# A change to a kernel

A Trainium2 kernel in Tile. Each change is traced through the code before it is run; then its result is given, and at the end why.

## The inputs

From the reference program:

~~~python
D_MODEL = 1024
BATCH = 1
SEQ = 512
DEPTH = 2
DEC_BATCH = 1
DEC_SEQ = 32
PAST_LEN = 128
CHUNK = 64
Q_BLOCK = 128
EPS = 1e-6
MLA_HEADS = 8
MLA_Q_RANK = 384
MLA_KV_RANK = 256
MLA_NOPE = 128
MLA_ROPE = 64
MLA_V = 128
ROPE_BASE = 10000.0
HG_HEADS = 4
HG_DK = 128
HG_DV = 128
FFN_DIM = 2816
CONV_W = 3
MLA_QK = MLA_NOPE + MLA_ROPE
MLA_VW = MLA_HEADS * MLA_V
HG_KW = HG_HEADS * HG_DK
HG_VW = HG_HEADS * HG_DV
IN_SPLITS = (MLA_Q_RANK, MLA_KV_RANK, MLA_ROPE, HG_KW, HG_KW, HG_VW, HG_VW, D_MODEL, D_MODEL)
IN_COLS = sum(IN_SPLITS)
IN_OFFSETS = tuple(int(o) for o in np.cumsum(IN_SPLITS)[:-1])
kernel_name = 'hybrid_mla_hgrn2_convffn_stream'
_drawn_inputs = setup_inputs
def setup_inputs(seed: int = 0) -> dict:
    key = jax.random.key(seed)
    ks = jax.random.split(key, 24)
    nrm = jax.random.normal
    f32 = jnp.float32
    def w(k, shape, fan_in):
        return nrm(k, shape, f32) * fan_in ** -0.5
    def gain(k, shape):
        return 1.0 + 0.02 * nrm(k, shape, f32)
    return {
        'x_prompt': nrm(ks[0], (BATCH, SEQ, D_MODEL), f32),
        'x_sample': nrm(ks[1], (DEC_BATCH, DEC_SEQ, D_MODEL), f32),
        'cache_mla_latent': nrm(ks[2], (DEPTH, DEC_BATCH, PAST_LEN, MLA_KV_RANK), f32),
        'cache_mla_krope': nrm(ks[3], (DEPTH, DEC_BATCH, PAST_LEN, MLA_ROPE), f32),
        'state_hgrn': 0.3 * nrm(ks[4], (DEPTH, DEC_BATCH, HG_HEADS, HG_DK, HG_DV), f32),
        'state_ffn_conv': nrm(ks[5], (DEPTH, DEC_BATCH, CONV_W - 1, FFN_DIM), f32),
        'norm_mix': gain(ks[6], (DEPTH, D_MODEL)),
        'w_in': w(ks[7], (DEPTH, D_MODEL, IN_COLS), D_MODEL),
        'q_norm': gain(ks[8], (DEPTH, MLA_Q_RANK)),
        'w_uq': w(ks[9], (DEPTH, MLA_Q_RANK, MLA_HEADS * MLA_QK), MLA_Q_RANK),
        'kv_norm': gain(ks[10], (DEPTH, MLA_KV_RANK)),
        'w_ukv': w(ks[11], (DEPTH, MLA_KV_RANK, MLA_HEADS * (MLA_NOPE + MLA_V)), MLA_KV_RANK),
        'lb_logits': 0.5 * nrm(ks[12], (DEPTH, HG_KW), f32),
        'hgrn_norm': gain(ks[13], (DEPTH, HG_DV)),
        'w_proj_a': w(ks[14], (DEPTH, MLA_VW, D_MODEL), MLA_VW),
        'w_proj_b': w(ks[15], (DEPTH, HG_VW, D_MODEL), HG_VW),
        'w_out': w(ks[16], (DEPTH, D_MODEL, D_MODEL), D_MODEL),
        'norm_ffn': gain(ks[17], (DEPTH, D_MODEL)),
        'w_up': w(ks[18], (DEPTH, D_MODEL, 2 * FFN_DIM), D_MODEL),
        'conv_w': w(ks[19], (DEPTH, CONV_W, FFN_DIM), CONV_W),
        'conv_b': 0.02 * nrm(ks[20], (DEPTH, FFN_DIM), f32),
        'w_down': w(ks[21], (DEPTH, FFN_DIM, D_MODEL), FFN_DIM),
        'norm_final': gain(ks[22], (D_MODEL,)),
    }
def setup_inputs(seed=0):
    import zlib
    import numpy as np
    out = dict(_drawn_inputs(seed))
    spreads = {}
    factors = {'state_hgrn': 3.43,
     'q_norm': 8.0,
     'kv_norm': 2.712,
     'hgrn_norm': 5.485,
     'conv_b': 3.739,
     'norm_final': 2.83}
    for name, (base, spread) in spreads.items():
        noise = np.random.default_rng([zlib.crc32(name.encode()), seed]).standard_normal(out[name].shape)
        drawn = base * np.exp(spread * noise) if base else spread * noise
        out[name] = __import__('jax').numpy.asarray(drawn.astype(out[name].dtype))
    for name, factor in factors.items():
        out[name] = (out[name] * factor).astype(out[name].dtype)
    return out
~~~

## The kernel

This version passes the check below. Parts that the changes do not touch are left out, as marked.

~~~python
from contextlib import ExitStack
import numpy as np
import concourse.bass as bass
import concourse.tile as tile
from concourse import mybir
from concourse._compat import with_exitstack
F32 = mybir.dt.float32
F32R = mybir.dt.float32r
U8 = mybir.dt.uint8
AF = mybir.ActivationFunctionType
ALU = mybir.AluOpType
AX = mybir.AxisListType
PSUM = bass.MemoryType.PSUM
DRAM = bass.MemoryType.DRAM
P = 128
L = 2
D = 1024
ND = D // P
SP = 512
SS = 32
T = SP + SS
TH = T // 2
PAST = 128
KW = SP + PAST + SS
KH = KW // 2
LW = 768
HEADS = 8
QR_K = 3
KV_K = 2
HG = 4
FF = 2816
NF = FF // P
NFH = NF // 2
EPS = 1e-6
ATT_SCALE = 1.0 / float(np.sqrt(192.0))
HG_SCALE = 128.0 ** -0.5
NEG = -1e30
U_HF, U_HQ, U_HI, U_HG, U_CQ, U_CKV, U_KR, U_GA, U_GB = 0, 4, 8, 12, 16, 19, 21, 22, 30
NU_IN = 38
V_MIX, V_FFN, V_Q, V_KV, V_HN, V_CW, V_CB, V_END = 0, 8, 16, 19, 21, 22, 88, 110
# ... lines 41 to 53 stand in the diff
    ps_l = ec(tc.tile_pool(name="ps_l", bufs=2, space=PSUM))
    ps_s = ec(tc.tile_pool(name="ps_s", bufs=4, space=PSUM))
    vec = const.tile([P, NV], F32, name="vec")
    nc.sync.dma_start(vec, io["vec"])
    ident = const.tile([P, P], F32, name="ident")
    nc.sync.dma_start(ident, io["ident"])
    cos = const.tile([P, T], F32, name="cos")
    sin = const.tile([P, T], F32, name="sin")
    masks = const.tile([P, 8, P], U8, name="masks")
    ones = const.tile([P, P], F32, name="ones")
    nc.vector.memset(ones, 1.0)
    eps = const.tile([P, 1], F32, name="eps")
    nc.vector.memset(eps, EPS)
    def bt(name, dtype=F32R):
        return blk.tile([P, T], dtype, tag="b", name=name)
    def tt(name, dtype=F32):
        return tmp.tile([P, T], dtype, tag="t", name=name)
    def lin_ps(name):
        return ps_l.tile([P, 2, 512], F32, tag="l", name=name)
    def s_ps(name):
        return ps_s.tile([P, 512], F32, tag="s", name=name)
    def split(hi, lo, src):
        nc.scalar.copy(hi, src)
        nc.vector.tensor_sub(lo, src, hi)
    def load_w(src, nk, m, name):
        raw = wts.tile([P, 1024], F32, tag="raw", name=f"raw_{name}", bufs=3)
        hi = wts.tile([P, 1024], F32R, tag="whi", name=f"whi_{name}", bufs=2)
        lo = wts.tile([P, 1024], F32R, tag="wlo", name=f"wlo_{name}", bufs=2)
        n = nk * m
        nc.sync.dma_start(raw[:, :n], src)
        split(hi[:, :n], lo[:, :n], raw[:, :n])
# ... lines 85 to 91 stand in the diff
        for k in range(nk):
            steps += [(ws[k][0], xs[k][0]), (ws[k][1], xs[k][0]), (ws[k][0], xs[k][1])]
        for i, (w, x) in enumerate(steps):
            for t in range(2):
                nc.tensor.matmul(
# ... lines 97 to 111 stand in the diff
    class Norm:
        def __init__(self, name):
            self.name, self.total = name, None
        def add(self, x):
            if self.total is None:
# ... lines 117 to 123 stand in the diff
        norm.add(x)
        hi, lo = bt(f"hhi_{name}"), bt(f"hlo_{name}")
        g = vec[:, gcol:gcol + 1]
        nc.scalar.activation(hi, x, AF.Copy, scale=g)
        nc.vector.scalar_tensor_tensor(lo, x, g, hi, op0=ALU.mult, op1=ALU.subtract)
        return hi, lo
# ... lines 130 to 136 stand in the diff
        mf = tmp.tile([P, 4, P], F32, tag="t", name=f"maskf{i}")
        nc.sync.dma_start(mf, io["masks"][:, 4 * i:4 * i + 4, :])
        nc.gpsimd.tensor_copy(masks[:, 4 * i:4 * i + 4, :], mf)
    nc.sync.dma_start(cos, io["cos"])
    nc.sync.dma_start(sin, io["sin"])
    lbs, omls = [], []
    lg = [vec[:, V_LB + l * HG:V_LB + (l + 1) * HG] for l in range(L)]
    def st(name):
        return const.tile([P, HG], F32, name=name)
    mx = st("lb_mx")
    nc.vector.tensor_max(mx, lg[0], lg[1])
    es = []
    for l in range(L):
        e = st(f"lb_e{l}")
        nc.vector.tensor_sub(e, lg[l], mx)
        nc.scalar.activation(e, e, AF.Exp)
        es.append(e)
# ... lines 154 to 157 left out
    for l in range(L):
        nc.vector.tensor_mul(es[l], es[l], sm)
        if cum is None:
            cum = es[0]
        else:
            c2 = st(f"lb_c{l}")
            nc.vector.tensor_add(c2, cum, es[l])
            cum = c2
        lb, oml = st(f"lb_{l}"), st(f"oml_{l}")
        nc.vector.tensor_sub(lb, cum, es[0])
        nc.vector.tensor_scalar(oml, lb, -1.0, 1.0, op0=ALU.mult, op1=ALU.add)
        lbs.append(lb)
        omls.append(oml)
    xsrc = [io["x"][:, j, :] for j in range(ND)]
    for l in range(L):
# ... lines 173 to 186 stand in the diff
            lat = [(mp.tile([P, LW], F32R, name=f"lath{l}_{i}"), mp.tile([P, LW], F32R, name=f"latl{l}_{i}")) for i in range(KV_K)]
            krh = mp.tile([P, KW], F32R, name=f"krh{l}")
            krl = mp.tile([64, KW], F32R, name=f"krl{l}")
            gates = dram.tile([2 * ND, P, T], F32, name=f"gates{l}")
            ob = []
            with ExitStack() as hs:
                hp = hs.enter_context(tc.tile_pool(name=f"hg{l}", bufs=2))
                h1 = hs.enter_context(tc.tile_pool(name=f"hgo{l}", bufs=1))
                sA = h1.tile([P, P], F32, name=f"sA{l}")
                nc.gpsimd.memset(sA, 0.0)
# ... lines 197 to 203 stand in the diff
                Sn = h1.tile([P, HG, P], F32, name=f"Sn{l}")
                At = [h1.tile([P, 4, P], F32, name=f"At{l}_{i}") for i in range(2)]
# ... lines 206 to 211 stand in the diff
                        ps = s_ps(f"A_{name}_{mi}")
                        for c in range(nch):
                            s = slice(c * P, (c + 1) * P)
                            nc.tensor.matmul(ps[:, s], kk[:, s], qq[:, s], start=True, stop=True)
                        mk = masks[:, mi:mi + 1, :].to_broadcast([P, nch, P])
                        nc.vector.copy_predicated(
                            A.rearrange("p (c t) -> p c t", c=nch), mk,
# ... lines 219 to 224 stand in the diff
                        nb = ntok // (2 * m)
                        Fv = F.rearrange("p (b a) -> p b a", a=2)
                        Qv = Q.rearrange("p (b a m) -> p b a m", a=2, m=m)[:, :, 1, :]
                        Kv = K.rearrange("p (b a m) -> p b a m", a=2, m=m)[:, :, 0, :]
                        nc.vector.tensor_mul(Qv, Qv, Fv[:, :, 0:1].to_broadcast([P, nb, m]))
                        nc.vector.tensor_mul(Kv, Kv, Fv[:, :, 1:2].to_broadcast([P, nb, m]))
                        F2 = FL[:, off:off + nb]
# ... lines 232 to 356 stand in the diff
                    nc.sync.dma_start(lr[:, SP:SP + PAST], io["c_lat"][l, :, i, :])
                    nc.gpsimd.memset(lr[:, KW:LW], 0.0)
                    nc.vector.scalar_tensor_tensor(lr[:, 0:SP], zs[i][:, 0:SP], g(V_KV + i), rc[:, 0:SP], op0=ALU.mult, op1=ALU.mult)
                    nc.vector.scalar_tensor_tensor(lr[:, SP + PAST:KW], zs[i][:, SP:T], g(V_KV + i), rc[:, SP:T], op0=ALU.mult, op1=ALU.mult)
# ... lines 361 to 414 stand in the diff
                        parts.append((hi, lo))
                    order = [parts[0][0], parts[1][0], parts[0][1], parts[1][1]]
                    for i in range(4):
                        t = bt(f"qr{l}_{4 * hq + i}")
# ... lines 419 to 446 stand in the diff
                            i = 0
                            for k in range(KV_K):
                                for w, x in ((0, 0), (1, 0), (0, 1)):
# ... lines 450 to 456 stand in the diff
                        for i, (a, b) in enumerate(rows):
# ... lines 458 to 464 stand in the diff
                        ptl = ap.tile([P, 4, 2 * P], F32R, tag="ptl", name=f"ptl{nm}_{half}")
                        nc.gpsimd.memset(pth[:, nkb - 1, 0:P].bitcast(F32), 0.0)
# ... lines 467 to 480 stand in the diff
                            last = kp == nkb // 2 - 1
                            for a in range(2):
                                kb = 2 * kp + a
                                for qi in range(2):
                                    if last and a == 1 and qi == 0:
                                        continue
                                    nc.tensor.transpose(pw[:, a, qi * P:(qi + 1) * P], pr[qi][:, kb * P:(kb + 1) * P], ident)
                            if last:
                                for a in range(2):
# ... lines 490 to 512 stand in the diff
                    sph = ap.tile([P, 2 * SS], F32R, tag="sph", name=f"sph{nm}")
# ... lines 514 to 519 stand in the diff
                        for v, p in ((vh, sph), (vl, sph), (vh, spl)):
                            nc.tensor.matmul(
                                ps[:, 0:SS], v[0:rr, 4 + a, vo:vo + P], p[0:rr, a * SS:(a + 1) * SS],
                                start=(i == 0), stop=(i == 5),
# ... lines 524 to 529 stand in the diff
            nc.sync.dma_start(sg, gates[j])
            nc.sync.dma_start(mb, gates[ND + j])
            ws = load_w(io["w_pa"][l, j], ND, P, f"pa{l}_{j}")
            ps = linear(ws, oa, TH, f"ps_pa{l}_{j}")
            nc.vector.tensor_mul(two(sg), ps, two(sg))
            nc.gpsimd.tensor_add(sg, sg, mb)
            hi, lo = bt(f"mh{l}_{j}"), bt(f"ml{l}_{j}")
            split(hi, lo, sg)
            mix.append((hi, lo))
        norm = Norm(f"f{l}")
        x1 = dram.tile([ND, P, T], F32, name=f"x1_{l}")
        h2 = []
        for j in range(ND):
            x = tt(f"xo{l}_{j}")
            nc.sync.dma_start(x, xsrc[j])
            ws = load_w(io["w_o"][l, j], ND, P, f"wo{l}_{j}")
            ps = linear(ws, mix, TH, f"ps_o{l}_{j}")
            nc.vector.tensor_add(two(x), ps, two(x))
            nc.sync.dma_start(x1[j], x)
            h2.append(prep(x, vb + V_FFN + j, norm, f"f{l}_{j}"))
        h = h2
        with ExitStack() as fs:
            fp = fs.enter_context(tc.tile_pool(name=f"ffn{l}", bufs=2))
            f1 = fs.enter_context(tc.tile_pool(name=f"ffn1{l}", bufs=1))
# ... lines 554 to 560 stand in the diff
            norm = Norm(f"n{l}")
            hn = []
            yt = []
            for fh in range(2):
                inter = []
                for fi in range(NFH):
# ... lines 567 to 572 stand in the diff
                    nc.vector.tensor_mul(ae[:, 2:2 + TH], ps[:, 0, :], r[:, 0:TH])
                    nc.vector.tensor_mul(ae[:, 2 + TH:2 + SP], ps[:, 1, 0:SP - TH], r[:, TH:SP])
                    nc.vector.tensor_mul(ae[:, SP + 4:SP + 4 + SS], ps[:, 1, SP - TH:TH], r[:, SP:T])
                    nc.gpsimd.tensor_copy(co[:, fb, 0:2], ae[:, SP:SP + 2])
                    nc.gpsimd.tensor_copy(co[:, fb, 2:4], ae[:, SP + SS + 2:SP + SS + 4])
# ... lines 578 to 580 left out
                    nc.scalar.activation(y, ae[:, 2:2 + N], AF.Identity, scale=cw(2), bias=g(V_CB + fb))
                    nc.vector.scalar_tensor_tensor(y, ae[:, 1:1 + N], cw(1), y, op0=ALU.mult, op1=ALU.add)
                    nc.vector.scalar_tensor_tensor(y, ae[:, 0:N], cw(0), y, op0=ALU.mult, op1=ALU.add)
                    nc.scalar.activation(y, y, AF.Gelu_apprx_tanh)
                    gr = fp.tile([P, T], F32, tag="gr", name=f"gr{nm}")
                    nc.gpsimd.tensor_mul(gr[:, 0:SP], y[:, 0:SP], r[:, 0:SP])
                    nc.gpsimd.tensor_mul(gr[:, SP:T], y[:, SP + 2:T + 2], r[:, SP:T])
                    ps = linear(load_w(io["w_up"][l, NF + fb], ND, P, f"uv{nm}"), h, TH, f"ps_uv{nm}")
                    nc.vector.tensor_mul(two(gr), ps, two(gr))
                    hi = f1.tile([P, T], F32R, tag=f"ih{fi}", name=f"ih{nm}")
                    lo = f1.tile([P, T], F32R, tag=f"il{fi}", name=f"il{nm}")
                    split(hi, lo, gr)
                    inter.append((hi, lo))
                for j in range(ND):
# ... lines 595 to 597 left out
                    src = io["w_dn"][l, fh, j]
                    ws = load_w(src[:, 0:6 * P], 6, P, f"da{nm}") + load_w(src[:, 6 * P:NFH * P], NFH - 6, P, f"db{nm}")
# ... lines 600 to 619 left out
_OUTS = {
# ... lines 621 to 627 left out
    l, k, _ = w.shape
# ... lines 629 to 633 left out
def _constants():
    half = 32
# ... lines 636 to 638 left out
    cos = np.tile(np.cos(ang).astype(np.float32), (4, 1))
    sin = np.tile(np.sin(ang).astype(np.float32), (4, 1))
# ... lines 641 to 647 left out
def _inputs(a):
    ar = np.arange
    o = np.cumsum([0, 384, 256, 64, 512, 512, 512, 512, 1024, 1024])
    cq, ckv, krr, hq, hf, hi, hg, ga, gb = (ar(o[i], o[i + 1]) for i in range(9))
# ... lines 652 to 682 left out
def kernel(**inputs):
# ... lines 684 to 686 left out
    arrays, io = {}, {}
    for name, v in _inputs({k: np.asarray(v) for k, v in inputs.items()}).items():
        arrays[f"in_{name}"] = v
        io[name] = nc.dram_tensor(f"in_{name}", v.shape, mybir.dt.from_np(v.dtype), kind="ExternalInput").ap()
    for name, shape in _OUTS.items():
        io[name] = nc.dram_tensor(f"out_{name}", shape, F32, kind="ExternalOutput").ap()
# ... lines 693 to 695 left out
    y, lat, kr, hg, cv = (np.asarray(r[f"out_{n}"]) for n in _OUTS)
    y = y.transpose(2, 1, 0).reshape(T, D)
    lat = lat.transpose(0, 3, 2, 1).reshape(L, T, 256)
    kr = kr.transpose(0, 2, 1)
    hg = hg.transpose(1, 0, 3, 2, 4)
# ... lines 701 to 707 left out
~~~

## The check

Each version is built for the chip and then run in the instruction-level simulator with its race detector on. The run must end, and the outputs must be finite and agree with the reference within bounds. A version can fail by a data race, a semaphore race, a deadlock, NaN or inf, wrong values, a read of memory that it has not written, or a refusal by the build. The simulator fills memory that was never written with NaN and refuses most reads of bytes that still belong to an earlier tile. Tile gives a tile its slot at its first write; tiles of one tag take their slots in the order in which the code first writes them, while other ready work may be reordered; a deadlock over slots is found when the kernel is built.

## Change 1, to the kernel above

~~~diff
--- before.py
+++ after.py
@@ -41,13 +41,28 @@
 V_FINAL = 2 * V_END
 V_LB = V_FINAL + 8
 NV = V_LB + 2 * HG
+class Side:
+    def __init__(self):
+        self.queue, self.busy = [], False
+    def add(self, work):
+        self.queue.append(work)
+    def step(self):
+        if self.busy or not self.queue:
+            return
+        self.busy = True
+        if next(self.queue[0], self) is self:
+            self.queue.pop(0)
+        self.busy = False
+    def finish(self):
+        while self.queue:
+            self.step()
 @with_exitstack
 def trunk(ctx, tc, io):
     nc = tc.nc
     ec = ctx.enter_context
     const = ec(tc.tile_pool(name="const", bufs=1))
     wts = ec(tc.tile_pool(name="wts", bufs=2))
-    blk = ec(tc.tile_pool(name="blk", bufs=38))
+    blk = ec(tc.tile_pool(name="blk", bufs=35))
     tmp = ec(tc.tile_pool(name="tmp", bufs=4))
     small = ec(tc.tile_pool(name="small", bufs=1))
     dram = ec(tc.tile_pool(name="dram", bufs=1, space=DRAM))
@@ -85,7 +100,8 @@
         return [(hi[:, k * m:(k + 1) * m], lo[:, k * m:(k + 1) * m]) for k in range(nk)]
     def halves(ps, n):
         return ps[:, :, 0:n]
-    def linear(ws, xs, n, name):
+    side = Side()
+    def linear(ws, xs, n, name, every=6):
         ps = lin_ps(name)
         nk = len(xs)
         steps = []
@@ -97,15 +113,18 @@
                     ps[:, t, 0:n], w, x[:, t * n:(t + 1) * n],
                     start=(i == 0), stop=(i == len(steps) - 1),
                 )
+            if i % every == every - 1:
+                side.step()
         return halves(ps, n)
     def two(x, n=TH):
         return x.rearrange("p (a b) -> p a b", a=2)
     def rstd(total, dim, name):
-        ps = lin_ps(f"pn_{name}")
+        s = tmp.tile([P, T], F32, tag="sd", name=f"sd_{name}", bufs=1)
         for t in range(2):
-            nc.tensor.matmul(ps[:, t, 0:TH], ones, total[:, t * TH:(t + 1) * TH], start=True, stop=True)
-        s = tt(f"sd_{name}")
-        nc.scalar.activation(two(s), halves(ps, TH), AF.Sqrt, bias=eps, scale=1.0 / dim)
+            ps = s_ps(f"pn_{name}_{t}")
+            h = slice(t * TH, (t + 1) * TH)
+            nc.tensor.matmul(ps[:, 0:TH], ones, total[:, h], start=True, stop=True)
+            nc.scalar.activation(s[:, h], ps[:, 0:TH], AF.Sqrt, bias=eps, scale=1.0 / dim)
         r = tmp.tile([P, T], F32, tag="r", name=f"r_{name}", bufs=2)
         nc.vector.reciprocal(r, s)
         return r
@@ -117,7 +136,7 @@
                 self.total = tmp.tile([P, T], F32, tag="ss", name=f"ss_{self.name}", bufs=2)
                 nc.scalar.activation(self.total, x, AF.Square)
             else:
-                sq = tt(f"sq_{self.name}")
+                sq = tmp.tile([P, T], F32, tag="sq", name=f"sq_{self.name}", bufs=1)
                 nc.scalar.activation(sq, x, AF.Square)
                 nc.gpsimd.tensor_add(self.total, self.total, sq)
     def prep(x, gcol, norm, name):
@@ -130,7 +149,7 @@
     norm = Norm("in")
     h = []
     for j in range(ND):
-        x = tt(f"x_{j}")
+        x = bt(f"x_{j}", F32)
         nc.sync.dma_start(x, io["x"][:, j, :])
         h.append(prep(x, V_MIX + j, norm, f"in{j}"))
     for i in range(2):
@@ -173,14 +192,17 @@
         vb = l * V_END
         def g(col, n=1):
             return vec[:, vb + col:vb + col + n]
-        r = rstd(norm.total, float(D), f"m{l}")
-        def unit(u, name):
-            ws = load_w(io["w_in"][l, u], ND, P, f"{name}{l}")
-            return linear(ws, h, TH, f"ps_{name}{l}")
+        r = None
         def scaled(ps, name, out=None):
+            nonlocal r
+            if r is None:
+                r = rstd(norm.total, float(D), f"m{l}")
             z = out if out is not None else tt(name)
             nc.vector.tensor_mul(two(z), ps, two(r))
             return z
+        def unit(u, name, out=None):
+            ws = load_w(io["w_in"][l, u], ND, P, f"{name}{l}")
+            return scaled(linear(ws, h, TH, f"ps_{name}{l}"), f"z_{name}{l}", out)
         with ExitStack() as mixer:
             mp = mixer.enter_context(tc.tile_pool(name=f"mix{l}", bufs=1))
             cqn = []
@@ -197,7 +219,7 @@
                 sq0 = h1.tile([P, HG, SS], F32, name=f"sq0{l}")
                 sQ = h1.tile([P, HG, SS], F32, name=f"sQ{l}")
                 sK = h1.tile([P, HG, SS], F32, name=f"sK{l}")
-                sF = h1.tile([P, HG, 2 * SS], F32, name=f"sF{l}")
+                sF = h1.tile([P, HG, SS], F32, name=f"sF{l}")
                 sV = h1.tile([P, HG, SS], F32, name=f"sV{l}")
                 S0 = h1.tile([P, HG, P], F32, name=f"S0{l}")
                 nc.sync.dma_start(S0, io["state"][l])
@@ -206,6 +228,7 @@
                 for a in At:
                     nc.gpsimd.memset(a, 0.0)
                 swish, osb = [], []
+                fends = {}
                 def levels(q0, Q, K, F1, FL, A, ntok, top, name):
                     nch = ntok // P
                     def products(kk, qq, mi):
@@ -219,6 +242,7 @@
                             ps[:, :ntok].rearrange("p (c t) -> p c t", c=nch),
                         )
                     products(K, q0, 7)
+                    yield
                     m, F, off, mi = 1, F1, 0, 0
                     while True:
                         products(K, Q, mi)
@@ -232,125 +256,170 @@
                         nc.vector.tensor_mul(F2, Fv[:, :, 0], Fv[:, :, 1])
                         off += nb
                         F, m, mi = F2, 2 * m, mi + 1
+                        yield
                         if m == top:
-                            return F
+                            fends[name] = F
+                            return
+                def scan(hh, q0, Q, K, f, vt):
+                    nm = f"{l}_{hh}"
+                    A = At[hh % 2].rearrange("p c t -> p (c t)")
+                    FL = hp.tile([P, SP], F32, tag="FL", name=f"FL{nm}")
+                    yield from levels(q0[:, :SP], Q[:, :SP], K[:, :SP], f[:, :SP], FL, A, SP, P, nm)
+                    Fend = fends[nm]
+                    pk = s_ps(f"pk{nm}")
+                    for c in range(4):
+                        nc.tensor.transpose(pk[:, c * P:(c + 1) * P], K[:, c * P:(c + 1) * P], ident)
+                    kt = hp.tile([P, SP], F32, tag="kt", name=f"kt{nm}")
+                    nc.scalar.copy(kt, pk)
+                    yield
+                    po = s_ps(f"po{nm}")
+                    pS = s_ps(f"pS{nm}")
+                    for c in range(4):
+                        s = slice(c * P, (c + 1) * P)
+                        nc.tensor.matmul(pS[:, s], kt[:, s], vt[:, s], start=True, stop=True)
+                    Ss = [None]
+                    for c in range(4):
+                        s = slice(c * P, (c + 1) * P)
+                        S2 = hp.tile([P, P], F32, tag="S", name=f"S{nm}_{c}", bufs=4)
+                        if c == 0:
+                            nc.scalar.copy(S2, pS[:, s])
+                        else:
+                            nc.vector.scalar_tensor_tensor(S2, Ss[-1], Fend[:, c:c + 1], pS[:, s], op0=ALU.mult, op1=ALU.add)
+                        Ss.append(S2)
+                    nc.sync.dma_start(io["hgrn"][l, 0, :, hh, :], Ss[-1])
+                    yield
+                    for c in range(4):
+                        s = slice(c * P, (c + 1) * P)
+                        nc.tensor.matmul(po[:, s], vt[:, s], A[:, s], start=True, stop=(c == 0))
+                        if c:
+                            nc.tensor.matmul(po[:, s], Ss[c], Q[:, s], start=False, stop=True)
+                        if c == 1:
+                            yield
+                    o = bt(f"o{nm}", F32)
+                    nc.scalar.copy(o[:, :SP], po)
+                    osb.append(o)
+                    yield
+                def scan_sample():
+                    flat = lambda x: x.rearrange("p h t -> p (h t)")
+                    sFL = h1.tile([P, P], F32, name=f"sFL{l}")
+                    yield from levels(flat(sq0), flat(sQ), flat(sK), flat(sF), sFL, sA, P, SS, f"s{l}")
+                    Fend = fends[f"s{l}"]
+                    pv = s_ps(f"spv{l}")
+                    nc.tensor.transpose(pv[:, 0:P], flat(sV), ident)
+                    nc.tensor.transpose(pv[:, P:2 * P], flat(sK), ident)
+                    svk = h1.tile([P, 2 * P], F32, name=f"svk{l}")
+                    nc.scalar.copy(svk, pv[:, :2 * P])
+                    sKb = h1.tile([P, HG, P], F32, name=f"sKb{l}")
+                    nc.gpsimd.memset(sKb, 0.0)
+                    for hh in range(HG):
+                        s = slice(hh * SS, (hh + 1) * SS)
+                        nc.gpsimd.tensor_copy(sKb[s, hh, :], svk[s, P:2 * P])
+                    yield
+                    po = s_ps(f"spo{l}")
+                    nc.tensor.matmul(po[:, :P], svk[:, 0:P], sA, start=True, stop=False)
+                    for hh in range(HG):
+                        s = slice(hh * SS, (hh + 1) * SS)
+                        nc.tensor.matmul(po[:, s], S0[:, hh, :], sQ[:, hh, :], start=False, stop=(hh == HG - 1))
+                    for hh in range(HG):
+                        nc.scalar.copy(osb[hh][:, SP:T], po[:, hh * SS:(hh + 1) * SS])
+                    yield
+                    pS = s_ps(f"spS{l}")
+                    for hh in range(HG):
+                        nc.tensor.matmul(pS[:, hh * P:(hh + 1) * P], sKb[:, hh, :], svk[:, 0:P], start=True, stop=True)
+                    for hh in range(HG):
+                        nc.vector.scalar_tensor_tensor(
+                            Sn[:, hh, :], S0[:, hh, :], Fend[:, hh:hh + 1], pS[:, hh * P:(hh + 1) * P],
+                            op0=ALU.mult, op1=ALU.add,
+                        )
+                    nc.sync.dma_start(io["hgrn"][l, 1], Sn)
+                    yield
+                def gated_norm():
+                    for hh in range(HG):
+                        nm = f"{l}_{hh}"
+                        o = osb[hh]
+                        sq = hp.tile([P, T], F32, tag="f", name=f"osq{nm}")
+                        nc.scalar.activation(sq, o, AF.Square)
+                        ro = rstd(sq, 128.0, f"o{nm}")
+                        nc.vector.scalar_tensor_tensor(o, o, g(V_HN), ro, op0=ALU.mult, op1=ALU.mult)
+                        nc.gpsimd.tensor_mul(o, o, swish[hh])
+                        hi, lo = bt(f"obh{nm}"), bt(f"obl{nm}")
+                        split(hi, lo, o)
+                        ob.append((hi, lo))
+                        yield
                 for hh in range(HG):
                     nm = f"{l}_{hh}"
-                    z = scaled(unit(U_HF + hh, f"hf{hh}_"), f"zf{nm}")
+                    z = unit(U_HF + hh, f"hf{hh}_")
                     f = hp.tile([P, T], F32, tag="f", name=f"f{nm}")
                     nc.scalar.activation(f, z, AF.Sigmoid)
                     nc.vector.tensor_scalar(f, f, omls[l][:, hh:hh + 1], lbs[l][:, hh:hh + 1], op0=ALU.mult, op1=ALU.add)
                     K = hp.tile([P, T], F32, tag="K", name=f"K{nm}")
                     nc.vector.tensor_scalar(K, f, -1.0, 1.0, op0=ALU.mult, op1=ALU.add)
-                    z = scaled(unit(U_HQ + hh, f"hq{hh}_"), f"zq{nm}")
+                    z = unit(U_HQ + hh, f"hq{hh}_")
                     q0 = hp.tile([P, T], F32, tag="q0", name=f"q0{nm}")
                     nc.scalar.activation(q0, z, AF.Sigmoid)
                     nc.vector.scalar_tensor_tensor(q0, z, HG_SCALE, q0, op0=ALU.mult, op1=ALU.mult)
                     Q = hp.tile([P, T], F32, tag="Q", name=f"Q{nm}")
                     nc.vector.tensor_mul(Q, q0, f)
-                    zi = scaled(unit(U_HI + hh, f"hi{hh}_"), f"zi{nm}")
+                    zi = unit(U_HI + hh, f"hi{hh}_")
                     nc.gpsimd.tensor_copy(sq0[:, hh, :], q0[:, SP:T])
                     nc.gpsimd.tensor_copy(sQ[:, hh, :], Q[:, SP:T])
                     nc.gpsimd.tensor_copy(sK[:, hh, :], K[:, SP:T])
-                    nc.gpsimd.tensor_copy(sF[:, hh, 0:SS], f[:, SP:T])
+                    nc.gpsimd.tensor_copy(sF[:, hh, :], f[:, SP:T])
                     nc.gpsimd.tensor_copy(sV[:, hh, :], zi[:, SP:T])
                     pv = s_ps(f"pv{nm}")
                     for c in range(4):
                         nc.tensor.transpose(pv[:, c * P:(c + 1) * P], zi[:, c * P:(c + 1) * P], ident)
                     vt = hp.tile([P, SP], F32, tag="vt", name=f"vt{nm}")
                     nc.scalar.copy(vt, pv)
-                    z = scaled(unit(U_HG + hh, f"hg{hh}_"), f"zg{nm}")
+                    z = unit(U_HG + hh, f"hg{hh}_")
                     sw = bt(f"sw{nm}", F32)
                     nc.scalar.activation(sw, z, AF.Sigmoid)
                     nc.gpsimd.tensor_mul(sw, sw, z)
                     swish.append(sw)
-                    A = At[hh % 2].rearrange("p c t -> p (c t)")
-                    FL = hp.tile([P, SP], F32, tag="FL", name=f"FL{nm}")
-                    Fend = levels(q0[:, :SP], Q[:, :SP], K[:, :SP], f[:, :SP], FL, A, SP, P, nm)
-                    pk = s_ps(f"pk{nm}")
-                    for c in range(4):
-                        nc.tensor.transpose(pk[:, c * P:(c + 1) * P], K[:, c * P:(c + 1) * P], ident)
-                    kt = hp.tile([P, SP], F32, tag="kt", name=f"kt{nm}")
-                    nc.scalar.copy(kt, pk)
-                    po = s_ps(f"po{nm}")
-                    S = None
-                    for c in range(4):
-                        s = slice(c * P, (c + 1) * P)
-                        nc.tensor.matmul(po[:, s], vt[:, s], A[:, s], start=True, stop=(c == 0))
-                        if c:
-                            nc.tensor.matmul(po[:, s], S, Q[:, s], start=False, stop=True)
-                        pS = s_ps(f"pS{nm}_{c}")
-                        nc.tensor.matmul(pS[:, :P], kt[:, s], vt[:, s], start=True, stop=True)
-                        S2 = hp.tile([P, P], F32, tag="S", name=f"S{nm}_{c}")
-                        if c == 0:
-                            nc.scalar.copy(S2, pS[:, :P])
-                        else:
-                            nc.vector.scalar_tensor_tensor(S2, S, Fend[:, c:c + 1], pS[:, :P], op0=ALU.mult, op1=ALU.add)
-                        S = S2
-                    nc.sync.dma_start(io["hgrn"][l, 0, :, hh, :], S)
-                    o = bt(f"o{nm}", F32)
-                    nc.scalar.copy(o[:, :SP], po)
-                    osb.append(o)
-                flat = lambda x: x.rearrange("p h t -> p (h t)")
-                sFf = h1.tile([P, P], F32, name=f"sFf{l}")
-                nc.gpsimd.tensor_copy(sFf.rearrange("p (h t) -> p h t", h=HG), sF[:, :, 0:SS])
-                sFL = h1.tile([P, P], F32, name=f"sFL{l}")
-                Fend = levels(flat(sq0), flat(sQ), flat(sK), sFf, sFL, sA, P, SS, f"s{l}")
-                pv = s_ps(f"spv{l}")
-                nc.tensor.transpose(pv[:, 0:P], flat(sV), ident)
-                nc.tensor.transpose(pv[:, P:2 * P], flat(sK), ident)
-                svk = h1.tile([P, 2 * P], F32, name=f"svk{l}")
-                nc.scalar.copy(svk, pv[:, :2 * P])
-                sKb = h1.tile([P, HG, P], F32, name=f"sKb{l}")
-                nc.gpsimd.memset(sKb, 0.0)
-                for hh in range(HG):
-                    s = slice(hh * SS, (hh + 1) * SS)
-                    nc.gpsimd.tensor_copy(sKb[s, hh, :], svk[s, P:2 * P])
-                po = s_ps(f"spo{l}")
-                nc.tensor.matmul(po[:, :P], svk[:, 0:P], sA, start=True, stop=False)
-                for hh in range(HG):
-                    s = slice(hh * SS, (hh + 1) * SS)
-                    nc.tensor.matmul(po[:, s], S0[:, hh, :], sQ[:, hh, :], start=False, stop=(hh == HG - 1))
-                pS = s_ps(f"spS{l}")
-                for hh in range(HG):
-                    nc.tensor.matmul(pS[:, hh * P:(hh + 1) * P], sKb[:, hh, :], svk[:, 0:P], start=True, stop=True)
-                for hh in range(HG):
-                    nc.vector.scalar_tensor_tensor(
-                        Sn[:, hh, :], S0[:, hh, :], Fend[:, hh:hh + 1], pS[:, hh * P:(hh + 1) * P],
-                        op0=ALU.mult, op1=ALU.add,
-                    )
-                nc.sync.dma_start(io["hgrn"][l, 1], Sn)
-                for hh in range(HG):
-                    nm = f"{l}_{hh}"
-                    o = osb[hh]
-                    nc.scalar.copy(o[:, SP:T], po[:, hh * SS:(hh + 1) * SS])
-                    sq = tt(f"osq{nm}")
-                    nc.scalar.activation(sq, o, AF.Square)
-                    ro = rstd(sq, 128.0, f"o{nm}")
-                    nc.vector.scalar_tensor_tensor(o, o, g(V_HN), ro, op0=ALU.mult, op1=ALU.mult)
-                    nc.gpsimd.tensor_mul(o, o, swish[hh])
-                    hi, lo = bt(f"obh{nm}"), bt(f"obl{nm}")
-                    split(hi, lo, o)
-                    ob.append((hi, lo))
+                    side.add(scan(hh, q0, Q, K, f, vt))
+                side.add(scan_sample())
+                side.add(gated_norm())
                 n = Norm(f"cq{l}")
                 zs = []
                 for i in range(QR_K):
-                    z = bt(f"zc{l}_{i}", F32)
-                    scaled(unit(U_CQ + i, f"cq{i}_"), None, z)
+                    z = unit(U_CQ + i, f"cq{i}_", bt(f"zc{l}_{i}", F32))
                     n.add(z)
                     zs.append(z)
+                z = unit(U_KR, "kr_")
                 rc = rstd(n.total, 384.0, f"cq{l}")
                 for i in range(QR_K):
                     nc.vector.scalar_tensor_tensor(zs[i], zs[i], g(V_Q + i), rc, op0=ALU.mult, op1=ALU.mult)
                     cqn.append((bt(f"cqh{l}_{i}"), bt(f"cql{l}_{i}")))
                     split(*cqn[i], zs[i])
+                zsw = tt(f"zks{l}")
+                for q in range(4):
+                    src, dst = z[(q ^ 1) * 32:(q ^ 1) * 32 + 32, :], zsw[q * 32:q * 32 + 32, :]
+                    if q % 2 == 0:
+                        nc.vector.tensor_scalar_mul(dst, src, -1.0)
+                    else:
+                        nc.vector.tensor_copy(dst, src)
+                kr = h1.tile([P, KW], F32, name=f"kr{l}")
+                nc.sync.dma_start(kr[0:64, SP:SP + PAST], io["c_kr"][l])
+                nc.sync.dma_start(kr[64:128, SP:SP + PAST], io["c_kr"][l])
+                nc.vector.tensor_mul(z, z, cos)
+                nc.vector.tensor_mul(zsw, zsw, sin)
+                nc.vector.tensor_add(kr[:, 0:SP], z[:, 0:SP], zsw[:, 0:SP])
+                nc.vector.tensor_add(kr[:, SP + PAST:KW], z[:, SP:T], zsw[:, SP:T])
+                nc.sync.dma_start(io["krope"][l, :, 0:SP], kr[0:64, 0:SP])
+                nc.sync.dma_start(io["krope"][l, :, SP:T], kr[0:64, SP + PAST:KW])
+                nc.scalar.copy(krh, kr)
+                nc.vector.tensor_sub(krl, kr[0:64, :], krh[0:64, :])
                 n = Norm(f"ckv{l}")
                 zs = []
                 for i in range(KV_K):
-                    z = tt(f"zv{l}_{i}")
-                    scaled(unit(U_CKV + i, f"ckv{i}_"), None, z)
+                    z = unit(U_CKV + i, f"ckv{i}_", bt(f"zv{l}_{i}", F32))
                     n.add(z)
                     zs.append(z)
+                def gate(u, i):
+                    z = unit(u, f"gate{i}_")
+                    nc.scalar.activation(z, z, AF.Sigmoid)
+                    nc.sync.dma_start(gates[i], z)
+                gate(U_GA, 0)
                 rc = rstd(n.total, 256.0, f"ckv{l}")
                 for i in range(KV_K):
                     lr = h1.tile([P, LW], F32, tag="lr", name=f"lr{l}_{i}")
@@ -361,54 +430,21 @@
                     nc.sync.dma_start(io["lat"][l, :, i, 0:SP], lr[:, 0:SP])
                     nc.sync.dma_start(io["lat"][l, :, i, SP:T], lr[:, SP + PAST:KW])
                     split(*lat[i], lr)
-                z = tt(f"zkr{l}")
-                scaled(unit(U_KR, "kr_"), None, z)
-                zsw = tt(f"zks{l}")
-                for q in range(4):
-                    src, dst = z[(q ^ 1) * 32:(q ^ 1) * 32 + 32, :], zsw[q * 32:q * 32 + 32, :]
-                    if q % 2 == 0:
-                        nc.vector.tensor_scalar_mul(dst, src, -1.0)
-                    else:
-                        nc.vector.tensor_copy(dst, src)
-                kr = mp.tile([P, KW], F32, name=f"kr{l}")
-                nc.sync.dma_start(kr[0:64, SP:SP + PAST], io["c_kr"][l])
-                nc.sync.dma_start(kr[64:128, SP:SP + PAST], io["c_kr"][l])
-                nc.vector.tensor_mul(z, z, cos)
-                nc.vector.tensor_mul(zsw, zsw, sin)
-                nc.vector.tensor_add(kr[:, 0:SP], z[:, 0:SP], zsw[:, 0:SP])
-                nc.vector.tensor_add(kr[:, SP + PAST:KW], z[:, SP:T], zsw[:, SP:T])
-                nc.sync.dma_start(io["krope"][l, :, 0:SP], kr[0:64, 0:SP])
-                nc.sync.dma_start(io["krope"][l, :, SP:T], kr[0:64, SP + PAST:KW])
-                nc.scalar.copy(krh, kr)
-                nc.vector.tensor_sub(krl, kr[0:64, :], krh[0:64, :])
-                for j in range(ND):
-                    z = scaled(unit(U_GA + j, f"ga{j}_"), f"zga{l}_{j}")
-                    nc.scalar.activation(z, z, AF.Sigmoid)
-                    nc.sync.dma_start(gates[j], z)
-                for j in range(ND):
-                    z = scaled(unit(U_GB + j, f"gb{j}_"), f"zgb{l}_{j}")
-                    nc.scalar.activation(z, z, AF.Sigmoid)
-                    ws = load_w(io["w_pb"][l, j], HG, P, f"pb{l}_{j}")
-                    ps = linear(ws, ob, TH, f"ps_pb{l}_{j}")
-                    nc.vector.tensor_mul(two(z), ps, two(z))
-                    nc.sync.dma_start(gates[ND + j], z)
+                for j in range(1, 2 * ND):
+                    gate(U_GA + j, j)
+                side.finish()
             oa = []
             with ExitStack() as asx:
                 ap = asx.enter_context(tc.tile_pool(name=f"att{l}", bufs=2))
-                a1 = asx.enter_context(tc.tile_pool(name=f"att1{l}", bufs=1))
-                qr = {}
+                qr, qn, kn, vn = {}, {}, {}, {}
                 def rope_q(hq):
                     ps1 = linear(load_w(io["w_uq"][l, HEADS + hq], QR_K, P, f"uq1{l}_{hq}"), cqn, TH, f"ps_q1{l}_{hq}")
-                    q1 = tt(f"q1{l}_{hq}")
-                    nc.scalar.copy(two(q1), ps1)
                     ps2 = linear(load_w(io["w_uq"][l, HEADS + 2 + hq], QR_K, P, f"uq2{l}_{hq}"), cqn, TH, f"ps_q2{l}_{hq}")
-                    q2 = tt(f"q2{l}_{hq}")
-                    nc.scalar.copy(two(q2), ps2)
                     parts = []
-                    for a, b, op in ((q1, q2, ALU.subtract), (q2, q1, ALU.add)):
-                        x, y = bt("rx", F32), bt("ry", F32)
-                        nc.vector.tensor_mul(x, a, cos)
-                        nc.vector.tensor_mul(y, b, sin)
+                    for a, b, op in ((ps1, ps2, ALU.subtract), (ps2, ps1, ALU.add)):
+                        x, y = tt("rx"), tt("ry")
+                        nc.vector.tensor_mul(two(x), a, two(cos))
+                        nc.vector.tensor_mul(two(y), b, two(sin))
                         nc.vector.tensor_tensor(x, x, y, op=op)
                         hi, lo = bt("rh"), bt("rl")
                         split(hi, lo, x)
@@ -419,28 +455,23 @@
                         for c, src in enumerate(order):
                             nc.sync.dma_start(t[c * 32:(c + 1) * 32, :].bitcast(F32), src[i * 32:(i + 1) * 32, :].bitcast(F32))
                         qr[4 * hq + i] = t
-                def softmax(out, s, n, name):
-                    st = ap.tile([P, 3], F32, tag="st", name=f"st{name}", bufs=4)
-                    nc.vector.reduce_max(st[:n, 0:1], s, axis=AX.X)
-                    nc.vector.tensor_scalar_mul(st[:n, 0:1], st[:n, 0:1], -ATT_SCALE)
-                    nc.scalar.activation(out, s, AF.Exp, bias=st[:n, 0:1], scale=ATT_SCALE, accum_out=st[:n, 1:2])
-                    nc.vector.reciprocal(st[:n, 2:3], st[:n, 1:2])
-                    nc.vector.tensor_scalar_mul(out, out, st[:n, 2:3])
-                for hd in range(HEADS):
+                def project(hd):
                     nm = f"{l}_{hd}"
                     if hd % 4 == 0:
                         rope_q(hd // 4)
                     ps = linear(load_w(io["w_uq"][l, hd], QR_K, P, f"uq{nm}"), cqn, TH, f"ps_q{nm}")
                     qh, ql = bt(f"qh{nm}"), bt(f"ql{nm}")
                     split(two(qh), two(ql), ps)
+                    qn[hd] = qh, ql
                     ps = linear(load_w(io["w_uk"][l, hd], KV_K, P, f"uk{nm}"), lat, KH, f"ps_k{nm}")
                     kh = ap.tile([P, KW], F32R, tag="kh", name=f"kh{nm}")
                     kl = ap.tile([P, KW], F32R, tag="kl", name=f"kl{nm}")
                     split(two(kh), two(kl), ps)
+                    kn[hd] = kh, kl
                     if hd % 2 == 0:
                         wv = load_w(io["w_uv"][l, hd // 2], KV_K, 2 * P, f"uv{nm}")
-                        vh = ap.tile([P, 6, 2 * P], F32R, tag="vh", name=f"vh{nm}", bufs=1)
-                        vl = ap.tile([P, 6, 2 * P], F32R, tag="vl", name=f"vl{nm}", bufs=1)
+                        vh = ap.tile([P, 6, 2 * P], F32R, tag="vh", name=f"vh{nm}")
+                        vl = ap.tile([P, 6, 2 * P], F32R, tag="vl", name=f"vl{nm}")
                         for t in range(6):
                             ps = s_ps(f"ps_v{nm}_{t}")
                             s = slice(t * P, (t + 1) * P)
@@ -450,7 +481,22 @@
                                     nc.tensor.matmul(ps[:, :2 * P], lat[k][x][:, s], wv[k][w], start=(i == 0), stop=(i == 5))
                                     i += 1
                             split(vh[:, t, :], vl[:, t, :], ps[:, :2 * P])
+                            if t % 2:
+                                side.step()
+                        vn[hd] = vn[hd + 1] = vh, vl
+                def softmax(out, s, n, name):
+                    st = ap.tile([P, 3], F32, tag="st", name=f"st{name}", bufs=4)
+                    nc.vector.reduce_max(st[:n, 0:1], s, axis=AX.X)
+                    nc.vector.tensor_scalar_mul(st[:n, 0:1], st[:n, 0:1], -ATT_SCALE)
+                    nc.scalar.activation(out, s, AF.Exp, bias=st[:n, 0:1], scale=ATT_SCALE, accum_out=st[:n, 1:2])
+                    nc.vector.reciprocal(st[:n, 2:3], st[:n, 1:2])
+                    nc.vector.tensor_scalar_mul(out, out, st[:n, 2:3])
+                def attend(hd):
+                    nm = f"{l}_{hd}"
                     vo = (hd % 2) * P
+                    qh, ql = qn.pop(hd)
+                    kh, kl = kn.pop(hd)
+                    vh, vl = vn.pop(hd)
                     q4 = qr.pop(hd)
                     rows = ((qh, kh), (ql, kh), (qh, kl))
                     def scores(ps, qs, ks):
@@ -458,7 +504,15 @@
                             nc.tensor.matmul(ps, a[:, qs], b[:, ks], start=(i == 0), stop=False)
                         nc.tensor.matmul(ps, q4[:, qs], krh[:, ks], start=False, stop=False)
                         nc.tensor.matmul(ps, q4[0:64, qs], krl[:, ks], start=False, stop=True)
-                    po = s_ps(f"po{nm}")
+                    def block(qb):
+                        nk = (qb + 1) * P
+                        ps = s_ps(f"sc{nm}_{qb}")
+                        scores(ps[:, :max(nk, 2 * P)], slice(qb * P, (qb + 1) * P), slice(0, max(nk, 2 * P)))
+                        nc.vector.memset(ps[0:64, nk - 64:nk], NEG)
+                        p = ap.tile([P, 512], F32, tag="p", name=f"p{nm}_{qb}", bufs=3)
+                        softmax(p[:, :nk], ps[:, :nk], P, f"{nm}_{qb}")
+                        return p
+                    hi, lo = bt(f"oah{nm}"), bt(f"oal{nm}")
                     for half in range(2):
                         nkb = 2 * half + 2
                         pth = ap.tile([P, 4, 2 * P], F32R, tag="pth", name=f"pth{nm}_{half}")
@@ -467,14 +521,8 @@
                         nc.gpsimd.memset(ptl[:, nkb - 1, 0:P].bitcast(F32), 0.0)
                         pr = []
                         for qi in range(2):
-                            qb = 2 * half + qi
-                            nk = (qb + 1) * P
-                            ps = s_ps(f"sc{nm}_{qb}")
-                            scores(ps[:, :max(nk, 2 * P)], slice(qb * P, (qb + 1) * P), slice(0, max(nk, 2 * P)))
-                            nc.vector.memset(ps[0:64, nk - 64:nk], NEG)
-                            p = ap.tile([P, 512], F32, tag="p", name=f"p{nm}_{qb}", bufs=3)
-                            softmax(p[:, :nk], ps[:, :nk], P, f"{nm}_{qb}")
-                            pr.append(p)
+                            pr.append(block(2 * half + qi))
+                            yield
                         for kp in range(nkb // 2):
                             ps = s_ps(f"pt{nm}_{half}_{kp}")
                             pw = ps.rearrange("p (a q) -> p a q", a=2)
@@ -490,23 +538,26 @@
                                     split(pth[:, 2 * kp + a, a * P:2 * P], ptl[:, 2 * kp + a, a * P:2 * P], pw[:, a, a * P:2 * P])
                             else:
                                 split(pth[:, 2 * kp:2 * kp + 2, :], ptl[:, 2 * kp:2 * kp + 2, :], pw)
+                            yield
+                        po = s_ps(f"po{nm}_{half}")
                         i = 0
                         for kb in range(nkb):
                             for v, p in ((vh, pth), (vl, pth), (vh, ptl)):
                                 nc.tensor.matmul(
-                                    po[:, half * 2 * P:(half + 1) * 2 * P], v[:, kb, vo:vo + P], p[:, kb, :],
+                                    po[:, :2 * P], v[:, kb, vo:vo + P], p[:, kb, :],
                                     start=(i == 0), stop=(i == 3 * nkb - 1),
                                 )
                                 i += 1
-                    hi, lo = bt(f"oah{nm}"), bt(f"oal{nm}")
-                    split(hi[:, :SP], lo[:, :SP], po)
-                    oa.append((hi, lo))
+                        qs = slice(half * 2 * P, (half + 1) * 2 * P)
+                        split(hi[:, qs], lo[:, qs], po[:, :2 * P])
+                        yield
                     NK = PAST + SS
                     ps = s_ps(f"ss{nm}")
                     scores(ps[:, :NK], slice(T - P, T), slice(SP, KW))
                     sP = ap.tile([SS, NK], F32, tag="sP", name=f"sP{nm}")
                     nc.scalar.copy(sP, ps[P - SS:P, :NK])
                     softmax(sP, sP, SS, f"{nm}_s")
+                    yield
                     ps = s_ps(f"spt{nm}")
                     nc.tensor.transpose(ps[:, 0:SS], sP[:, 0:PAST], ident[0:SS, 0:SS])
                     nc.tensor.transpose(ps[0:SS, SS:2 * SS], sP[:, PAST:NK], ident[0:SS, 0:SS])
@@ -514,6 +565,7 @@
                     spl = ap.tile([P, 2 * SS], F32R, tag="spl", name=f"spl{nm}")
                     split(sph[:, 0:SS], spl[:, 0:SS], ps[:, 0:SS])
                     split(sph[0:SS, SS:2 * SS], spl[0:SS, SS:2 * SS], ps[0:SS, SS:2 * SS])
+                    yield
                     ps = s_ps(f"spo{nm}")
                     i = 0
                     for a, rr in ((0, P), (1, SS)):
@@ -524,6 +576,19 @@
                             )
                             i += 1
                     split(hi[:, SP:T], lo[:, SP:T], ps[:, 0:SS])
+                    oa.append((hi, lo))
+                    yield
+                project(0)
+                for hd in range(HEADS):
+                    side.add(attend(hd))
+                    if hd + 1 < HEADS:
+                        project(hd + 1)
+                    z = tt(f"zgb{l}_{hd}")
+                    nc.sync.dma_start(z, gates[ND + hd])
+                    ps = linear(load_w(io["w_pb"][l, hd], HG, P, f"pb{l}_{hd}"), ob, TH, f"ps_pb{l}_{hd}")
+                    nc.vector.tensor_mul(two(z), ps, two(z))
+                    nc.sync.dma_start(gates[ND + hd], z)
+                side.finish()
         mix = []
         for j in range(ND):
             sg, mb = tt(f"sga{l}_{j}"), tt(f"mb{l}_{j}")
@@ -554,7 +619,7 @@
             cs = f1.tile([P, NF, 2], F32, name=f"cs{l}")
             nc.sync.dma_start(cs, io["c_conv"][l])
             co = f1.tile([P, NF, 4], F32, name=f"co{l}")
-            r = rstd(norm.total, float(D), f"ff{l}")
+            total, r = norm.total, None
             x2 = dram.tile([ND, P, T], F32, name=f"x2_{l}")
             x3 = dram.tile([ND, P, T], F32, name=f"x3_{l}")
             last = l == L - 1
@@ -567,6 +632,8 @@
                     fb = fh * NFH + fi
                     nm = f"{l}_{fb}"
                     ps = linear(load_w(io["w_up"][l, fb], ND, P, f"ua{nm}"), h, TH, f"ps_ua{nm}")
+                    if r is None:
+                        r = rstd(total, float(D), f"ff{l}")
                     ae = fp.tile([P, SP + SS + 4], F32, tag="ae", name=f"ae{nm}")
                     nc.gpsimd.memset(ae[:, 0:2], 0.0)
                     nc.gpsimd.tensor_copy(ae[:, SP + 2:SP + 4], cs[:, fb, :])
~~~

### Trace

1. The hunks in order.
- A `Side` queue of generators is added. `blk` drops from 38 to 35 buffers.
- `linear` calls `side.step()` every six steps. `rstd` moves from tag `l` to tag `s`, with `sd` at bufs=1. `sq` gets its own tag, and the input `x` moves to tag `b`.
- `r` becomes lazy through `nonlocal`, and `unit` now scales.
- `sF` shrinks and `levels` yields. `scan`, `scan_sample` and `gated_norm` become side work, and tag `S` gets 4 buffers.
- The `cq`, `kr` and `ckv` order changes. The gates are written first, and `w_pb` moves into attention.
- `rope_q` reads PSUM directly. `vh` and `vl` go from 1 to 2 buffers. `project` and `attend` are split, with `attend` as side work.
- The FFN `r` is lazy.

2. `Side`. `if self.busy` stops nesting. `next(self.queue[0], self) is self` pops only on exhaustion, so a generator with y yields costs y+1 calls. `linear` has 3*nk steps. With nk=8 that is 24 steps and calls at i=5, 11, 17, 23: four. With nk=4 it makes two calls (i=5, 11). With nk=3 (9 steps) it makes one, and with nk=2 (6 steps) one.

3. HGRN pace: can head hh+2 want an `f` slot while head hh is unscanned? `levels` with top=128 yields 1+7=8 times. `scan` adds yields after `kt`, after the states, at `c == 1` and at the end, for 12 yields and 13 calls. A head has four units, so 16 calls. Scan 0 is exhausted inside head 1, before `f2`. Tags `f`, `K`, `q0`, `Q`, `vt` (bufs 2) are covered.

4. State indices. `Ss = [None]` then appends, so `Ss[c]` is the state after chunk c-1, as the old `S` was. Four `S` tiles are alive and the tag has 4 buffers. The next head's first `S` follows the last `po` matmul of this head. `po` spans one yield and holds one `s` bank. Each `po` column range is started and finished before the next start clears bits, so sums survive.

5. `pS` uses four `start=True` matmuls on disjoint columns of one bank. The Trainium skill (PSUM page) says a start clears bits, not data, and nothing accumulates here. `flat(sF)` is now 128 contiguous columns, written by four copies before `scan_sample` is queued. `osb[hh][:, SP:T]` is copied before `gated_norm` squares it, since the queue is sequential.

6. Tag `r` (bufs 2): the long-lived mixer `r` holds one slot. `rc` and `ro` are each consumed with no `linear` between creation and last use, so the second slot rotates. `norm` is rebound only after the first `scaled` call has read `norm.total`. Closed.

7. Tag `b` (35) in the mixer: 16 for `h`, 4 `sw`, 4 `o`, 3 `zc`, 6 `cqn` come to 33 before the `zc` tiles retire. Later 16+8+6+2 `zv`+2 new `ob` is 34. It fits.

8. Gates: `gate(U_GA, 0)` and `for j in range(1, 2 * ND)` with `U_GA + 8 == U_GB == 30` write `gates[0..15]`. Attention reads `gates[ND + hd]`, multiplies and writes it back. These are accesses to one tracked DRAM tile. `ob` is complete after `side.finish()`.

9. `rope_q`: `tensor_mul(two(x), a, two(cos))` has one PSUM input and one SBUF input, which is allowed. `ps1` and `ps2` fill both `l` slots and are consumed before the next `linear`. Side work takes no `l` tile.

10. Attention pace. `attend` yields: half 0 has 2 blocks, 1 `kp`, 1 `po`, which is 4. Half 1 has 2, 2, 1, which is 5. The sample part gives 3. That is 12 yields, 13 calls per head. Calls offered: `project` odd gives 2 (`uq`, `uk`). Even gives 2+3 (`if t % 2`), and head 4 adds 2 for `rope_q`. The `w_pb` linear gives 2.

11. Cumulative calls:
- `project(1)` reaches 2, pb0 4.
- `project(2)` 9, pb1 11.
- `project(3)` 13, pb2 15.
- `project(4)`: rope 17, `uq` 18, `uk` 19, then the value loop begins.

Attend 0 is exhausted at call 13. Attend 1 runs on calls 14 to 25. Call 19 is its sixth section, the second block of half 1. So the value loop of head 4 is written with attend 1 still owing `pt` kp0, `pt` kp1, `po` of half 1, `ss`, `spt` and `spo`.

12. Does being late in code order already block? Ready work may be reordered, so a late reader alone is not a cycle. `kh2` waits for attend 0, whose sections need only `s` tiles, `b` tiles written earlier in code order, and `ap` scratch. Head 2's `ps_v` tiles evacuate into the second `vh` slot, which is free. No cycle at head 2.

13. Head 4: `vh = ap.tile(..., tag="vh")` has bufs=2. The slots hold `vh0` (heads 0, 1) and `vh2` (heads 2, 3). `vh4` takes its slot at its first write, `split(vh[:, t, :], vl[:, t, :], ps[:, :2 * P])` with t=0, and must wait for the release of `vh0`. The last reader of `vh0` is attend 1's `v[0:rr, 4 + a, vo:vo + P]` in `spo`, section 12 (call 25).

14. Can attend 1 reach that section? Its sections take `s` tiles, and `ps_s` has bufs=4. First-write order in tag `s` from here:
- `v0`, `v1`
- `pt` kp0 (call 20)
- `v2`, `v3`
- `pt` kp1 (call 21)
- `v4`, `v5`
- `po` half 1 (call 22)
- later `ss`, `spt`, `spo`

`v0` and `v1` take two banks and cannot be evacuated, since both splits write `vh4`. `pt` kp0 takes a bank and returns it. `v2` and `v3` fill the remaining two. Four banks are now held by `v0` to `v3`, each released only after `vh4` has a slot.

15. The cycle: `pt` kp1 of head 1 needs an `s` bank. The banks wait on splits into `vh4`; `vh4` waits on the `vh0` release; that waits on `po` and `spo` of head 1, whose `s` tiles come after `pt` kp1 in the tag's order. Could reordering break it? Tiles of one tag are first written in code order, so `spo` cannot go ahead of `v0`. Evacuation has no other destination.

16. Is the count robust? Even without the extra pop call, attend 1 would be at section 7 before the value loop, with five left. `every` is left at its default by every printed caller in attention. The deciding lines are all printed.

17. FFN: `r = rstd(total, ...)` follows the first `ua` linear and precedes its use. `total` was saved before `norm` was rebound. Closed. The space total cannot be formed from the print.

18. Weighing: the HGRN interleaving, bank sums and gate traffic hold. The attention interleaving offers about 4 to 9 side calls per head against 13 needed, and at head 4 of layer 0 tags `s` and `vh` wait on each other on every schedule. The forecast is a slot deadlock, found while the kernel is built.

Verdict before the run: it deadlocks (chance of passing: 4 in 100).

### Result

The version deadlocked.

~~~text
DeadlockException: Deadlock detected!
Tile kh0_3_3781 (needed by I-3783, InstTensorCopy from kernel.py::91) is waiting for a slot of tag 'kh' of pool 'att0' (bufs=2); all of that tag's slots are held by kh0_1_3434, kh0_2_3570.
Tile ps_q20_1_3893 (needed by I-3894, InstMatmult from kernel.py::112) is waiting for a slot of tag 'l' of pool 'ps_l' (bufs=2); all of that tag's slots are held by ps_k0_3_3768, ps_q10_1_3860.
Tile whi_uk0_4_4007 (needed by I-4010, InstTensorCopy from kernel.py::91) is waiting for a slot of tag 'whi' of pool 'wts' (bufs=2); all of that tag's slots are held by whi_uq0_4_3960, whi_uq20_1_3888.
Tile raw_uq0_5_4193 (needed by I-4196, InstDMACopy from kernel.py::98) is waiting for a slot of tag 'raw' of pool 'wts' (bufs=3); all of that tag's slots are held by raw_pb0_3_4137, raw_uk0_4_4006, raw_uv0_4_4043.
Tile pth0_2_1_4418 (needed by I-4420, InstMemset from kernel.py::520) is waiting for a slot of tag 'pth' of pool 'att0' (bufs=2); all of that tag's slots are held by pth0_1_1_3978, pth0_2_0_4277.
Tile ptl0_2_1_4419 (needed by I-4421, InstMemset from kernel.py::521) is waiting for a slot of tag 'ptl' of pool 'att0' (bufs=2); all of that tag's slots are held by ptl0_1_1_3979, ptl0_2_0_4278.
If the tiles on a line above must be live at the same time, raise bufs= for their tag or give some of them another tag.
  line 760, in kernel: with tile.TileContext(nc) as tc:
~~~

## Trying a fix

The message names kh, l and whi rather than the vh of steps 13 to 15; the lag of step 11 stands. kh0_3 waits for kh0_1, whose last reader is attend 1's `ss` scores, call 23. ps_k0_3 waits for kh0_3; ps_k0_3 and ps_q10_1 fill tag `l`, so ps_q20_1 waits and uq20_1 keeps its whi slot. whi_uk0_4 waits, and uv0_4's weights queue behind it. Head 4's first `ps_v` tile needs those weights and precedes `ss` in tag `s`, which closes the cycle. The single `side.finish()` after the loop sets it off: about 4 to 9 calls serve 13 sections per head. A repair must write all of attend hd before project(hd + 2) writes `kh`. Draining each iteration covers `kh`, `vh` and `qn` together; more buffers would only postpone the backlog.

~~~diff
--- before.py
+++ after.py
@@ -589,5 +589,5 @@
                     nc.vector.tensor_mul(two(z), ps, two(z))
                     nc.sync.dma_start(gates[ND + hd], z)
-                side.finish()
+                    side.finish()
         mix = []
         for j in range(ND):
~~~

Each attend still interleaves with the next project and its `w_pb` linear, then drains. In code order `kh`, `vh` and `pth` never exceed two live tiles, and no `s` tile of attention survives a yield. Tag `b` peaks near 34 of 35, at head 6. No buffer is added. Risks are the left-out FFN lines under 35 `blk` buffers, and layer 1 or a numerical fault that the build deadlock hid; the printed counts favour a pass. Chance of passing: 87 in 100.

The patched version passed the check.

The run confirms that draining each iteration removes the deadlock, with 35 `blk` buffers; it was not on a chip. The patch cures the fault for the check, but sections left over after `w_pb` get no projection between them. A smaller `every` would offer more side calls. "13 sections per head" is 12 sections plus an exhausting call. "must write all" overstates it. Attend written through `ss`, section 10, is enough for `kh`, and through `spo` for `vh`, but even that is not always needed: `kh0_2` stands in code at call 6, before attend 0's `ss` at call 10, and the message shows it holding a slot. "more buffers would only postpone the backlog" is too strong as well: the loop has eight heads, and enough slots of a tag for all of them would remove the wait on that tag, if memory allowed. Attend 7 has no next project to interleave with.

## Why change 1 failed

The rule comes from the check's text: a tile takes its slot at its first write, and tiles of one tag are first written in code order. So a late reader is harmless only if it needs no slot ordered behind a tile that itself waits, directly or through other tags, for the producer that the reader holds up. Here the reader is attend 1's `ss`, the producer is `kh0_3`, and the tile between them is head 4's first `ps_v`. Before the change, the whole attention of a head stood in code before the next head's projections, so each last reader came before the tile that reused its slot.

On a chip. The build stops while the instructions are being ordered, so no program exists and nothing reaches a chip.

The trace in hindsight. The forecast was right. It rested on another cycle: step 18 says "tags `s` and `vh` wait on each other", but the message lists neither tag as waiting. Step 14's "`v0` and `v1` take two banks" was not reached in this build: the weights of head 4's `ps_v` tiles still queued behind `whi_uk0_4`.

Steps 10 and 11 found the real root, the lag of `attend`. Step 12 tested `kh2` and never tested `kh3`.

Step 9, "`ps1` and `ps2` fill both `l` slots", is false at head 4: `ps_k0_3` still holds one `l` slot, so `ps_q20_1` gets none.

The `vh4` cycle of steps 13 to 15 was not run alone. The patched version lacks it, as attend 1 is complete before `project(3)`.

To carry over. When consumers are interleaved as generators behind producers, count the side calls at each producer's first write of a tag whose slots are reused, for every tag and head. Check that the last reader of the tile whose slot it takes is already written in code, or needs no slot ordered behind that producer or behind any tile that waits for it through other tags.
